# A change to a kernel

A Trainium2 kernel in raw Bass. Each change is traced through the code before it is run; then its result is given, and at the end why.

## The inputs

From the reference program:

~~~python
D_MODEL = 1024
BATCH = 1
SEQ = 256
DEPTH = 2
DEC_BATCH = 8
DEC_SEQ = 1
PAST_LEN = 1024
PAGE_SIZE = 128
N_MIXERS = 2
N_SSM_LAYERS = (DEPTH + 1) // 2
N_ATTN_LAYERS = DEPTH // 2
EPS = 1e-6
SSM_EXPAND = 2
SSM_D_INNER = SSM_EXPAND * D_MODEL
SSM_HEAD_DIM = 64
SSM_HEADS = SSM_D_INNER // SSM_HEAD_DIM
SSM_GROUPS = 4
SSM_HEADS_PER_GROUP = SSM_HEADS // SSM_GROUPS
SSM_D_STATE = 128
CONV_WIDTH = 4
SSD_CHUNK = 128
SSM_CONV_DIM = SSM_D_INNER + 2 * SSM_GROUPS * SSM_D_STATE
SSM_IN_DIM = SSM_D_INNER + SSM_CONV_DIM + SSM_HEADS
DT_MIN = 0.001
DT_MAX = 0.1
ATTN_PATTERNS = ((128, 1), (512, 4), (2048, 16))
N_ATTN_GROUPS = len(ATTN_PATTERNS)
ATTN_HEAD_DIM = 64
ATTN_HEADS = D_MODEL // ATTN_HEAD_DIM
ATTN_WIDTH = ATTN_HEADS * ATTN_HEAD_DIM
ATTN_BLOCK = 128
ATTN_SCALE = ATTN_HEAD_DIM ** -0.5
N_EXPERT_GROUPS = 4
EXPERTS_PER_GROUP = 8
TOP_K_INNER = 2
D_EXPERT = 512
kernel_name = 'hybrid_ssd_dilated_swa_hmoe_step'
~~~

The reference program's inputs, by name, type and shape:

~~~text
x_prompt: float32 [1, 256, 1024]
x_sample: float32 [8, 1, 1024]
state_conv: float32 [1, 8, 3, 3072]
state_ssm: float32 [1, 8, 32, 64, 128]
cache_kv_w128: float32 [1, 8, 128, 2, 16, 64]
cache_kv_w512: float32 [1, 8, 512, 2, 16, 64]
cache_kv_w2048: float32 [1, 8, 1024, 2, 16, 64]
norm_mix: float32 [2, 1024]
norm_ffn: float32 [2, 1024]
norm_final: float32 [1024]
ssm_in_proj: float32 [1, 1024, 5152]
ssm_conv_w: float32 [1, 4, 3072]
ssm_conv_b: float32 [1, 3072]
ssm_dt_bias: float32 [1, 32]
ssm_a_log: float32 [1, 32]
ssm_d: float32 [1, 32]
ssm_norm: float32 [1, 2048]
ssm_out_proj: float32 [1, 2048, 1024]
attn_qkv: float32 [1, 1024, 9216]
attn_out: float32 [1, 1024, 1024]
moe_route_group: float32 [2, 1024, 4]
moe_route_expert: float32 [2, 4, 1024, 8]
moe_w_gate_up: float32 [2, 4, 8, 1024, 1024]
moe_w_down: float32 [2, 4, 8, 512, 1024]
~~~

## The kernel

This version passes the check below. Parts that the changes do not touch are left out, as marked.

~~~python
from contextlib import ExitStack
import concourse.bass as bass
from concourse import mybir
ALU = mybir.AluOpType
ACT = mybir.ActivationFunctionType
F32 = mybir.dt.float32
I32 = mybir.dt.int32
AX = mybir.AxisListType.X
P = 128
D = 1024
DT = D // P
TP = 256
NS = 8
T = TP + NS
ROWS = (P, P, NS)
EPS = 1e-6
DI = 2 * D
HD = 64
SH = DI // HD
SG = 4
N = 128
CD = DI + 2 * SG * N
CW = 4
CT = CD // P
XT_TILES = DI // P
TPG = XT_TILES // SG
IN_DIM = DI + CD + SH
PADW = CW - 1
SAMP0 = PADW + TP
# ... lines 30 to 35 stand in the diff
NGRP = len(PATTERNS)
KEYS = [min(w, PAST) // dil for w, dil in PATTERNS]
SCALE = HD ** -0.5
NEG = -1.0e30
EG = 4
# ... lines 41 to 43 left out
SLOTS = 64
# ... lines 45 to 54 left out
def bass_hybrid_step(nc, a, outs):
    (y_p, y_s, conv_p, conv_s, ssm_p, ssm_s, kv0_p, kv0_s, kv1_p, kv1_s, kv2_p, kv2_s) = outs
    kv_p = (kv0_p, kv1_p, kv2_p)
    kv_s = (kv0_s, kv1_s, kv2_s)
    caches = (a["cache_kv_w128"], a["cache_kv_w512"], a["cache_kv_w2048"])
    with ExitStack() as ctx:
        ctx.enter_context(nc.allow_non_contiguous_dma("short per-head vectors"))
        def sb(name, shape, dt=F32):
            return ctx.enter_context(nc.sbuf_tensor(name, shape, dt))
        def sem(name):
            return ctx.enter_context(nc.semaphore(name))
        ring = sb("ring", [P, RING, CH])
        X = sb("X", [P, 3, D])
        hT = sb("hT", [P, DT, T])
        ident = sb("ident", [P, P])
        upper = sb("upper", [P, P])
        strict = sb("strict", [P, P])
        ones = sb("ones", [P, P])
# ... lines 73 to 84 left out
        bank = [ctx.enter_context(nc.psum_tensor(f"bank{i}", [P, 512], F32)) for i in range(8)]
        class Area:
            def __init__(self, at=0):
                self.at = at
            def __call__(self, *shape):
                n = 1
                for s in shape:
                    n *= s
                v = arena[:, self.at:self.at + n]
                self.at += n
                assert self.at <= ARENA, self.at
                if len(shape) == 2:
                    return v.rearrange("p (a b) -> p a b", b=shape[1])
                if len(shape) == 3:
                    return v.rearrange("p (a b c) -> p a b c", b=shape[1], c=shape[2])
                if len(shape) == 4:
                    return v.rearrange("p (a b c d) -> p a b c d", b=shape[1], c=shape[2], d=shape[3])
                return v
# ... lines 103 to 109 left out
        conv_out = m(CT, T)
# ... lines 111 to 114 left out
        dA_tok = m(3, SH)
        cs_tok = m(2, SH)
        w_tok = m(2, SH)
        b_tok = m(2, SG * N)
        d_col = m(16)
        head_v = m(8)
        d_row = m(16)
        dAe = m(XT_TILES, NS)
        ysum = m(T)
        after_vec = m.at
# ... lines 125 to 132 left out
        xdt = m(2, TPG * P)
        xw = m(2, TPG * P)
        seg = m(2, 512)
        cbm = m(3, P)
# ... lines 137 to 149 stand in the diff
        cwrow = m(P)
        m = Area(0)
        xn_m = m(3, D)
        csr = m(CD)
# ... lines 154 to 175 left out
        gfin = m(D)
# ... lines 177 to 179 left out
        yT = qT
        V_in = Area(m.at)(2, NGRP, D)
# ... lines 182 to 187 left out
        mask = m(NGRP, 3 * P)
# ... lines 189 to 192 left out
        prod = m(NGRP, DT * NS)
        vTs = m(NGRP, DT * NS)
        O_st = m(5, 2, AH)
        M_, Mn, L_, al, rs = (O_st[:, i, :, :] for i in range(5))
# ... lines 197 to 202 stand in the diff
        y_s1 = K_in.rearrange("p a n -> p (a n)")[:, 1152:1344].rearrange("p (g c) -> p g c", g=NGRP)
        y_s2 = K_in.rearrange("p a n -> p (a n)")[:, 1344:1408]
        same = K_in.rearrange("p a n -> p (a n)")[:, 1408:1536]
        loads = [[sem(f"weights{l}_landed{i}") for i in range(RING)] for l in range(2)]
# ... lines 207 to 213 stand in the diff
        s_achain = sem("scalar_step")
# ... lines 215 to 222 left out
        n_xn = sem("norm_rows")
# ... lines 224 to 241 left out
        s_tkv = sem("scan_tokens_ready")
# ... lines 243 to 246 left out
        s_csb = sem("cs_broadcast")
        s_seg = sem("segments")
        s_dec = sem("decays")
        s_M = sem("scores_ready")
        s_yp = sem("scan_products")
        s_E = sem("offset_decay")
        s_y = sem("scan_rows")
        s_Sp = sem("state_products")
        s_S1 = sem("state_copied")
        s_So = sem("state_ready")
        s_Sst = [sem(f"state_stored{i}") for i in range(2)]
        s_dtk = sem("decode_rows_pe")
        s_dcv = sem("decode_rows_ready")
# ... lines 260 to 268 stand in the diff
        s_zs = sem("z_silu")
# ... lines 270 to 275 left out
        s_ot = sem("out_transposed")
# ... lines 277 to 280 left out
        m_ex = sem("router_exps")
# ... lines 282 to 288 stand in the diff
                self.cm = sem(f"shares_built{l}")
# ... lines 290 to 310 left out
        kvst = sem("kv_stored")
        h_s = sem("head_scores")
        h_m = sem("head_masked")
# ... lines 314 to 318 left out
        h_o = sem("head_output")
# ... lines 320 to 323 left out
        c_p = sem("sample_softmax_pe")
        c_v = sem("sample_softmax_vector")
# ... lines 326 to 340 stand in the diff
        def _(sp):
            def chunk_used(n):
                if n < 6:
# ... lines 344 to 349 stand in the diff
                dn = a["moe_w_down"][l].rearrange("g e (k p) n -> (g e) p k n", p=P)
                def chunk(j, pair, e):
                    slot = (MOE_SLOT[l] + j) % RING
                    half = slice((j // 2) * DE, (j // 2 + 1) * DE)
                    if j < 4:
                        sp.wait_ge(s.gu, pair * 2 + (j // 2 + 1))
                        src = gu[bass.ds(e + j % 2, 1), :, :, half]
                    else:
                        sp.wait_ge(s.dn, pair * 2 + (j - 3))
                        src = dn[bass.ds(e + (j - 4), 1)]
# ... lines 360 to 365 stand in the diff
                with sp.Fori(0, rounds) as r:
                    with sp.Fori(1, PAIRS) as q:
                        for j in range(6):
                            chunk(j, r * PAIRS + q, q * 2)
                    with sp.If(r + 1 < rounds):
                        for j in range(6):
# ... lines 372 to 379 stand in the diff
                    c = in_cols[n]
                    src = w_in[:, :, c:c + 512]
                    dst = ring[:, n % RING, :].rearrange("p (k n) -> p k n", k=DT)
                else:
                    c = (n - 10) * 256
# ... lines 385 to 390 stand in the diff
            for n in range(ATT_CHUNKS):
                slot = (STREAM_SLOT[1] + n) % RING
                if n < RING:
                    free = moes[0].gu if n < 4 else moes[0].dn
                    sp.wait_ge(free, rounds * NE + 1 + (n // 2 if n < 4 else n - 4))
                else:
                    sp.wait_ge(q_p, 4 * (n - RING + 1))
                if n < ATT_CHUNKS - 2:
                    g, j = n // 6, n % 6
                    c = (3 * g + 2 - j // 2) * D + (j % 2) * 512
                    src = qkv[:, :, c:c + 512]
                else:
                    c = (n - ATT_CHUNKS + 2) * 512
# ... lines 404 to 410 stand in the diff
        @block.gpsimd
        def _(pool):
            steps = [0]
            def link(ins):
                steps[0] += 1
                ins.then_inc(s_pchain, 1)
                pool.wait_ge(s_pchain, steps[0])
            def router_weights(l):
                pool.wait_ge(s_xa, 12 * l + 6)
                pool.dma_start(wr[:, :, 0:EG],
                               a["moe_route_group"][l].rearrange("(k p) g -> p k g", p=P)).then_inc(m_wr, 16)
# ... lines 422 to 438 stand in the diff
            pool.affine_select(out=ident[:, :], in_=ones[:, :], compare_op=ALU.is_equal, fill=0.0, base=0,
                               pattern=[[-1, P]], channel_multiplier=1).then_inc(s_const, 1)
            pool.affine_select(out=upper[:, :], in_=ones[:, :], compare_op=ALU.is_ge, fill=0.0, base=0,
                               pattern=[[1, P]], channel_multiplier=-1).then_inc(s_const, 1)
            pool.affine_select(out=strict[:, :], in_=ones[:, :], compare_op=ALU.is_gt, fill=0.0, base=0,
                               pattern=[[1, P]], channel_multiplier=-1).then_inc(s_const, 1)
            link(pool.affine_select(out=half[:, :], in_=ones[0:2, :], compare_op=ALU.is_ge, fill=0.0, base=0,
                                    pattern=[[1, P]], channel_multiplier=-HD))
            pool.affine_select(out=half[:, :], in_=half[:, :], compare_op=ALU.is_ge, fill=0.0, base=HD - 1,
                               pattern=[[-1, P]], channel_multiplier=HD).then_inc(s_const, 1)
            pool.iota(slot_no[:, :], [[1, SLOTS]], base=0, channel_multiplier=0,
                      allow_small_or_imprecise_dtypes=True).then_inc(s_const, 1)
# ... lines 451 to 456 left out
            for i, ct in enumerate(tile_order):
# ... lines 458 to 465 left out
                pool.tensor_copy(newc[:, ct, 0:PADW], raws[:, i % RAWS, TP:TP + PADW]).then_inc(s_nc, 1)
# ... lines 467 to 471 left out
            for t in range(XT_TILES):
                pool.wait_ge(s_So, t + 1)
                pool.dma_start(ssm_p[0, 0, 2 * t:2 * t + 2].rearrange("h p n -> (h p) n"),
# ... lines 475 to 499 stand in the diff
                link(pool.memset(mask[:, g, :], 0.0))
                for c0, c1, base in ((0, P, 0), (P, 3 * P, P)):
                    v_ = mask[:, g, c0:c1]
                    link(pool.affine_select(out=v_, in_=v_, compare_op=ALU.is_ge, fill=NEG, base=base,
                                            pattern=[[-1, c1 - c0]], channel_multiplier=1))
                    if g == 0:
                        link(pool.affine_select(out=v_, in_=v_, compare_op=ALU.is_ge, fill=NEG, base=P - base,
# ... lines 507 to 515 stand in the diff
                    n = KEYS[g]
                    if u >= 2:
                        pool.wait_ge(k_r, u - 1)
                    pool.dma_start(K_in[0:n, u % 2, :], cache_rows(g, b, 0)).then_inc(k_l[u % 2], 16)
            for g in range(NGRP):
# ... lines 521 to 524 left out
                pool.dma_start(kv_p[g][0, 0].rearrange("(c p) w h d -> p c (w h d)", p=P),
                               KV[:, lo:2, :, :].rearrange("p c w d -> p c (w d)")).then_inc(kvst, 16)
# ... lines 527 to 542 stand in the diff
                return pe.transpose(out, in_, ident[0:in_.shape[0], 0:in_.shape[0]])
            def norm(k, xn):
                pe.wait_ge(n_xn, 3 * (k + 1))
# ... lines 546 to 551 left out
            def moe(l):
# ... lines 553 to 640 left out
                for t, r in enumerate(ROWS):
                    for q in range(2):
                        j = 2 * t + q
                        if j >= 2:
# ... lines 645 to 658 stand in the diff
                    ct = 12 * q + c
                    mm = transpose(bank[5 + q][:, c * w:(c + 1) * w], csr[0:w, ct * P:(ct + 1) * P])
# ... lines 661 to 688 left out
            pe.wait_ge(s_tkv, 4)
# ... lines 690 to 696 left out
            for c in range(2):
# ... lines 698 to 703 stand in the diff
                    pe.wait_ge(s_So, TPG * g)
                for c in range(2):
                    for j in range(TPG):
                        mm = transpose(bank[6 + c][:, j * P:(j + 1) * P], conv_out[:, TPG * g + j, c * P:(c + 1) * P])
                    mm.then_inc(s_xtp, 1)
                pe.wait_ge(s_xdt, 2 * g + 2)
                Bg, Cg = conv_out[:, 16 + g, :], conv_out[:, 20 + g, :]
                for j, (cj, ci) in enumerate(((0, 0), (1, 1), (0, 1))):
                    mm = pe.matmul(bank[6][:, j * P:(j + 1) * P], Bg[:, cj * P:(cj + 1) * P], Cg[:, ci * P:(ci + 1) * P],
                                   start=True, stop=True)
# ... lines 714 to 729 stand in the diff
                    else:
                        pe.wait_ge(s_y, t - 1)
                    for h in range(2):
                        pe.matmul(yb[h * HD:(h + 1) * HD, 3 * P:4 * P],
# ... lines 734 to 944 left out
            mm.then_inc(c_p, 1)
            pe.wait_ge(c_v, 6 + NGRP)
            at = 0
            for g in range(NGRP):
                transpose(bank[6][0:KEYS[g], g * P:(g + 1) * P], p_s[:, at:at + KEYS[g]])
                mm = pe.matmul(bank[2][:, g * DT * NS:(g + 1) * DT * NS], PHp[:, g, :], fold[:, :],
                               start=True, stop=True)
                at += KEYS[g]
# ... lines 953 to 968 stand in the diff
# ... lines 969 to 989 left out
        def _(act):
# ... lines 991 to 999 left out
            def moe(l):
# ... lines 1001 to 1008 left out
                with act.Fori(0, rounds * PAIRS) as it:
# ... lines 1010 to 1016 left out
                    act.activation(CmT[:, :], bank[1][:, 0:T], ACT.Copy).then_inc(s.cpt, 1)
# ... lines 1018 to 1020 left out
# ... lines 1021 to 1026 stand in the diff
            act.wait_ge(s_dtp, 1)
            act.activation(spt[0:SH, 0, :], bank[4][0:SH, 0:T], ACT.Identity, bias=head_v[0:SH, 0:1]).then_inc(s_dtz, 1)
            act.activation(head_v[0:SH, 2:3], head_v[0:SH, 1:2], ACT.Exp).then_inc(s_dtz, 1)
            act.wait_ge(s_dte, 1)
            act.activation(spt[0:SH, 2, :], spt[0:SH, 1, :], ACT.Exp, scale=-1.0).then_inc(s_dtz, 1)
            for i in range(CT + 2):
                if i < CT:
# ... lines 1034 to 1040 left out
                    act.activation(raws[:, i % RAWS, PADW:PADW + TP], b[:, 0:TP], ACT.Copy).then_inc(s_raw, 1)
# ... lines 1042 to 1055 left out
                act.activation(newr[0:11, q % 2, :], bank[5 + q % 2][0:11, :], ACT.Copy).then_inc(s_nrw, 1)
# ... lines 1057 to 1064 stand in the diff
                    act.wait_ge(s_y, t - 1)
                act.activation(Et[:, t % 2, :], bank[4 + t % 2][:, 3 * P:4 * P], ACT.Exp).then_inc(s_E, 1)
# ... lines 1067 to 1069 left out
                act.activation(hout[:, t % 2, :], bank[7][:, N:2 * N], ACT.Copy).then_inc(s_S1, 1)
            act.wait_ge(s_dtk, 2)
            act.activation(dAe[:, :, :], bank[4][:, 0:XT_TILES * NS].rearrange("p (t b) -> p t b", b=NS),
                           ACT.Exp).then_inc(s_dcv, 1)
# ... lines 1074 to 1196 left out
        def _(v):
            steps = [0]
            def link(ins):
                steps[0] += 1
                ins.then_inc(s_chain, 1)
                v.wait_ge(s_chain, steps[0])
# ... lines 1203 to 1227 left out
            def moe(l):
# ... lines 1229 to 1290 left out
                def slots(col):
                    for t in range(3):
                        ins = v.tensor_tensor(Pm[:, t, :, :], slot_no[:, :].unsqueeze(1).to_broadcast([P, 2, SLOTS]),
                                              bc(rk[:, t, col].unsqueeze(2), 2, SLOTS), ALU.is_equal)
                    ins.then_inc(s.peq, 1)
                def shares(col):
                    for t in range(3):
                        ins = v.tensor_tensor(Cm[:, t, :, :], Pm[:, t, :, :],
# ... lines 1299 to 1305 left out
                def add(n):
# ... lines 1307 to 1313 left out
                with v.Fori(0, rounds * PAIRS) as it:
# ... lines 1315 to 1321 left out
                    add(it)
                    tokens(it + 1)
                add(rounds * PAIRS)
                v.wait_ge(s.acc, rounds * (8 * PAIRS) + 9)
# ... lines 1326 to 1332 stand in the diff
            norm(0, xn_m, gmix(0))
# ... lines 1334 to 1355 left out
            for i, ct in enumerate(tile_order):
# ... lines 1357 to 1362 left out
                for w in range(1, CW):
                    c = cwcol[:, w * CT + ct:w * CT + ct + 1]
                    ins = v.scalar_tensor_tensor(out=acc, in0=r[:, w:w + CONV], scalar=c, in1=acc,
# ... lines 1366 to 1371 left out
            v.tensor_copy(dt_tok[:, 0:2, :], bt[:, 0, 0:2, :]).then_inc(s_tkv, 1)
            v.tensor_copy(dt_tok[0:NS, 2, :], bt[0:NS, 0, 2, :]).then_inc(s_tkv, 1)
            v.tensor_copy(dA_tok[:, 0:2, :], bt[:, 1, 0:2, :]).then_inc(s_tkv, 1)
            v.tensor_copy(dA_tok[0:NS, 2, :], bt[0:NS, 1, 2, :]).then_inc(s_tkv, 1)
# ... lines 1376 to 1378 left out
            v.tensor_tensor(w_tok[:, :, :], bt[:, :, 1, :], cs_tok[:, :, :], ALU.subtract).then_inc(s_tkv, 1)
            v.wait_ge(s_tk, 3)
            for c in range(2):
                v.tensor_copy(b_tok[:, c, :], bank[2 + c][:, :]).then_inc(s_tkv, 1)
            v.memset(ysum[:, 0:4], 0.0).then_inc(s_tkv, 1)
            v.wait_ge(s_achain, 1)
# ... lines 1385 to 1392 stand in the diff
                    v.wait_ge(s_xtp, 2 * g + c + 1)
                    xv = xdt[:, c, :].rearrange("p (h d) -> p h d", d=HD)
                    link(v.tensor_tensor(xv, bank[6 + c][:, :].rearrange("p (h d) -> p h d", d=HD),
                                         dt_tok[:, c, hs].unsqueeze(2).to_broadcast([P, 2 * TPG, HD]), ALU.mult))
# ... lines 1397 to 1400 left out
                for j in range(2):
                    v.tensor_tensor(cbm[:, j, :], bank[6][:, j * P:(j + 1) * P], upper[:, :], ALU.mult).then_inc(s_cbm, 1)
# ... lines 1403 to 1431 stand in the diff
            v.wait_ge(s_dcv, 3)
            eye8 = ident[0:NS, 0:NS].unsqueeze(2).to_broadcast([NS, NS, N])
            def rows_to_diagonal(j, g):
                r = sb_rows[0:NS, j * 512 + g * N:j * 512 + (g + 1) * N].unsqueeze(1).to_broadcast([NS, NS, N])
                v.tensor_tensor(diagm[0:NS, :, :], r, eye8, ALU.mult).then_inc(s_cbp, 1)
            for t in range(XT_TILES):
                g = t // TPG
                if t % TPG == 0:
                    if g >= 1:
                        v.wait_ge(s_op, 2 * t)
# ... lines 1442 to 1448 left out
                    for q in range(2):
# ... lines 1450 to 1468 stand in the diff
            for t in range(XT_TILES):
                v.tensor_tensor(conv_out[:, t, :], conv_out[:, t, :], zT[:, t, :], ALU.mult).then_inc(s_g, 1)
# ... lines 1471 to 1473 left out
            v.tensor_scalar(ss[:, 0:3], ss[:, 0:3], 1.0 / DI, EPS, ALU.mult, ALU.add).then_inc(s_gs, 1)
            v.wait_ge(s_gq, 2)
            link(v.reciprocal(rstd[:, 0:3], rstd[:, 0:3]))
            for t, r in enumerate(ROWS):
                for q in range(2):
                    v.wait_ge(s_ot, 2 * t + q + 1)
# ... lines 1480 to 1561 left out
            for c in range(2):
                o = O[:, c, :].rearrange("p (h d) -> p h d", d=HD)
                v.tensor_tensor(o, o, bc(L_[:, c, :].unsqueeze(2), AH, HD), ALU.mult).then_inc(o_n, 1)
            v.wait_ge(c_p, 1)
            v.wait_ge(k_r, NS * NGRP)
            v.tensor_copy(same[:, :], bank[7][:, 0:P]).then_inc(c_v, 1)
            n_keys = sum(KEYS) + NGRP
            v.wait_ge(c_p, 2)
            link(v.tensor_reduce(s_st[:, 0:1], bank[7][:, 0:n_keys], AX, ALU.max))
            v.tensor_scalar(s_st[:, 1:2], s_st[:, 0:1], -SCALE, None, ALU.mult).then_inc(c_v, 1)
            v.wait_ge(c_a, 1)
            link(v.reciprocal(s_st[:, 3:4], s_st[:, 2:3]))
            v.tensor_scalar(p_s[:, 0:n_keys], p_s[:, 0:n_keys], s_st[:, 3:4], None, ALU.mult).then_inc(c_v, 1)
            v.wait_ge(c_v, NGRP + 3)
# ... lines 1576 to 1596 stand in the diff
            moe(1)
            v.wait_ge(n_ss, 15)
# ... lines 1599 to 1608 stand in the diff
       "moe_w_gate_up", "moe_w_down"]
OUTS = [(1, TP, D), (NS, 1, D), (1, 1, PADW, CD), (1, NS, PADW, CD), (1, 1, SH, HD, N), (1, NS, SH, HD, N),
        (1, 1, 128, 2, AH, HD), (1, NS, 1, 2, AH, HD), (1, 1, TP, 2, AH, HD), (1, NS, 1, 2, AH, HD),
# ... lines 1612 to 1626 left out
~~~

## The check

Each version is built for the chip and then run in the instruction-level simulator with its race detector on. The run must end, and the outputs must be finite and agree with the reference within bounds. A version can fail by a data race, a semaphore race, a deadlock, NaN or inf, wrong values, a read of memory that it has not written, or a refusal by the build. The simulator fills memory that was never written with NaN and refuses most reads of bytes that still belong to an earlier tile.

## Change 1, to the kernel above

~~~diff
--- before.py
+++ after.py
@@ -30,6 +30,7 @@
 RAW = SAMP0 + CW * NS
 CONV = RAW - PADW
 RAWS = 8
+STATES = 3
 AH = 16
 PATTERNS = ((128, 1), (512, 4), (2048, 16))
 PAST = 1024
@@ -137,13 +138,13 @@
         Et = m(2, P)
         y1 = m(2, P)
         hout = m(2, P)
+        st_in = m(STATES, NS, N)
+        st_y = m(NS, N)
+        dtx = m(TPG * P)
+        m = Area(after_vec)
         sb_rows = m(2 * SG * N)
         diagm = m(NS, N)
         Cb = m(NS, N)
-        st_in = m(2, 4, N)
-        st_y = m(4, N)
-        dtx = m(TPG * P)
-        eyes = m(NS)
         m = Area(conv_end)
         dtw = m(DT, SH)
         vrow = m(P)
@@ -197,6 +198,9 @@
         xn_a = Area(2 * DT * T)(3, D)
         fold = sb("fold", [P, DT * NS])
         s_st = sb("s_st", [P, 8])
+        quarter = sb("quarter", [P, 4])
+        own_head = mask.rearrange("p g k -> p (g k)")[:, 0:512]
+        y_own = mask.rearrange("p g k -> p (g k)")[:, 512:1024]
         p_s = K_in.rearrange("p a n -> p (a n)")[:, 0:384]
         pTs = K_in.rearrange("p a n -> p (a n)")[:, 384:768].rearrange("p (g c) -> p g c", g=NGRP)
         PHp = K_in.rearrange("p a n -> p (a n)")[:, 768:1152].rearrange("p (g c) -> p g c", g=NGRP)
@@ -207,7 +211,6 @@
         s_ld = loads[0]
         s_xld = sem("x_landed")
         s_vld = sem("vectors_landed")
-        s_csld = sem("conv_state_landed")
         s_dtld = sem("dt_weights_landed")
         s_const = sem("constants_made")
         s_chain = sem("vector_step")
@@ -260,9 +263,9 @@
         s_cbp = sem("decode_c_pe")
         s_cbv = sem("decode_c_ready")
         s_op = sem("decode_outer")
-        s_stl = [sem(f"decode_state_landed{i}") for i in range(2)]
+        s_stl = [sem(f"decode_state_landed{i}") for i in range(STATES)]
         s_h = sem("decode_state_new")
-        s_hst = [sem(f"decode_state_stored{i}") for i in range(2)]
+        s_hst = [sem(f"decode_state_stored{i}") for i in range(STATES)]
         s_ys = sem("decode_rows_summed")
         s_zp = sem("z_projected")
         s_zc = sem("z_copied")
@@ -282,7 +285,6 @@
         m_mk = sem("token_masks")
         m_rk = sem("token_ranks")
         m_R = sem("rounds_known")
-        m_t = sem("experts_transposed")
         class Moe:
             def __init__(self, l):
                 self.peq = sem(f"slots_built{l}")
@@ -326,15 +328,18 @@
         c_a = sem("sample_softmax_scalar")
         v_l = [sem(f"cache_values_landed{i}") for i in range(2)]
         v_p = sem("cache_values_summed")
+        y_o = sem("own_channels_masked")
         o_n = sem("rows_divided")
         o_t = sem("rows_transposed")
         o_c = sem("rows_copied")
-        s_fin = sem("final_rows")
         block = ctx.enter_context(nc.Block())
         w_in = a["ssm_in_proj"][0].rearrange("(k p) n -> p k n", p=P)
         w_out = a["ssm_out_proj"][0].rearrange("(k p) n -> p k n", p=P)
         in_cols = [2 * DI, 2 * DI + 512] + [DI + 512 * i for i in range(4)] + [512 * i for i in range(4)]
         tile_order = [16 + i for i in range(8)] + list(range(16))
+        def cache_rows(g, b, kv):
+            w, dil = PATTERNS[g]
+            return caches[g][0, b, :, kv].rearrange("(n s) h d -> s n (h d)", s=dil)[0]
         def wait_chunk(eng, n):
             eng.wait_ge(s_ld[n % RING], 16 * (n // RING + 1))
         @block.sync
@@ -344,6 +349,14 @@
                     sp.wait_ge(s_prj, 4 * (n + 1))
                 else:
                     sp.wait_ge(s_zp, 4 * (n - 5))
+            def values_in():
+                sp.wait_ge(h_o, DT * NGRP)
+                sp.wait_ge(kvst, 32 * NGRP)
+                for b in range(NS):
+                    if b >= 2:
+                        sp.wait_ge(v_p, b - 1)
+                    for g in range(NGRP):
+                        sp.dma_start(V_in[0:KEYS[g], b % 2, g, :], cache_rows(g, b, 1)).then_inc(v_l[b % 2], 16)
             def moe_stream(l):
                 s = moes[l]
                 gu = a["moe_w_gate_up"][l].rearrange("g e (k p) n -> (g e) p k n", p=P)
@@ -360,6 +373,8 @@
                     dst = ring[:, slot, :].rearrange("p (k n) -> p k n", n=src.shape[3])
                     sp.dma_start(dst, src.rearrange("o p k n -> (o p) k n")).then_inc(loads[l][slot], 16)
                 for j in range(6):
+                    if l == 1 and j == 4:
+                        values_in()
                     chunk(j, 0, 0)
                 sp.wait_ge(m_R, l + 1)
                 rounds = sp.value_load(rounds_i[0:1, 0:1], min_val=1, max_val=ROUNDS)
@@ -372,8 +387,23 @@
                             chunk(j, r * PAIRS + PAIRS, 0)
                     sp.nop()
                 return rounds
+            sp.dma_start(X[:, 0:2, :], a["x_prompt"][0].rearrange("(t p) d -> p t d", p=P)).then_inc(s_xld, 16)
+            sp.dma_start(X[0:NS, 2, :], a["x_sample"].rearrange("b s d -> (b s) d")).then_inc(s_xld, 16)
             sp.dma_start(dtw[:, :, :], w_in[:, :, IN_DIM - SH:IN_DIM]).then_inc(s_dtld, 16)
+            def states_in(t):
+                if t == 0:
+                    sp.wait_ge(s_y, 1)
+                if t >= STATES:
+                    sp.wait_ge(s_hst[t % STATES], 16 * (t // STATES))
+                    sp.wait_ge(s_ys, t - STATES + 1)
+                sp.dma_start(st_in[:, t % STATES, :, :], a["state_ssm"][0, :, 2 * t:2 * t + 2].rearrange(
+                    "b h p n -> (h p) b n")).then_inc(s_stl[t % STATES], 16)
             for n in range(SSM_CHUNKS):
+                if n >= 12:
+                    for t in (range(0, 5) if n == 12 else range(5, 9)):
+                        states_in(t)
+                if n == 0:
+                    sp.wait_ge(s_xld, 32)
                 if n >= RING:
                     chunk_used(n - RING)
                 if n < 10:
@@ -385,6 +415,8 @@
                     src = w_out[:, :, c:c + 256]
                     dst = ring[:, n % RING, :].rearrange("p (k n) -> p k n", k=16)
                 sp.dma_start(dst, src).then_inc(s_ld[n % RING], 16)
+            for t in range(9, XT_TILES):
+                states_in(t)
             rounds = moe_stream(0)
             qkv = a["attn_qkv"][0].rearrange("(k p) n -> p k n", p=P)
             wo = a["attn_out"][0].rearrange("(k p) n -> p k n", p=P)
@@ -404,7 +436,9 @@
                     src = wo[:, :, c:c + 512]
                 sp.dma_start(ring[:, slot, :].rearrange("p (k n) -> p k n", k=DT), src).then_inc(loads[1][slot], 16)
             moe_stream(1)
-            sp.wait_ge(s_fin, 3)
+            sp.dma_start(gfin[:, :], a["norm_final"].rearrange("(o d) -> o d", o=1).to_broadcast([P, D])
+                         ).then_inc(s_vld, 16)
+            sp.wait_ge(n_xn, 15)
             sp.dma_start(y_p[0].rearrange("(t p) d -> p t d", p=P), X[:, 0:2, :]).then_inc(s_out, 16)
             sp.dma_start(y_s.rearrange("b s d -> (b s) d"), X[0:NS, 2, :]).then_inc(s_out, 16)
             sp.wait_ge(s_out, 32)
@@ -422,17 +456,6 @@
                 for g in range(EG):
                     pool.dma_start(wr[:, :, EG + EPG * g:EG + EPG * (g + 1)],
                                    a["moe_route_expert"][l, g].rearrange("(k p) e -> p k e", p=P)).then_inc(m_wr, 16)
-            pool.dma_start(X[:, 0:2, :], a["x_prompt"][0].rearrange("(t p) d -> p t d", p=P)).then_inc(s_xld, 16)
-            pool.dma_start(X[0:NS, 2, :], a["x_sample"].rearrange("b s d -> (b s) d")).then_inc(s_xld, 16)
-            pool.dma_start(vrow[0:16, :], a["norm_mix"].rearrange("l (t p) -> (l t) p", p=P)).then_inc(s_vld, 16)
-            pool.dma_start(vrow[16:32, :], a["norm_ffn"].rearrange("l (t p) -> (l t) p", p=P)).then_inc(s_vld, 16)
-            pool.dma_start(vrow[32:48, :], a["ssm_norm"].rearrange("l (t p) -> (l t) p", p=P)).then_inc(s_vld, 16)
-            pool.dma_start(vrow[48:72, :], a["ssm_conv_b"].rearrange("l (t p) -> (l t) p", p=P)).then_inc(s_vld, 16)
-            pool.dma_start(cwrow[0:96, :], a["ssm_conv_w"].rearrange("l w (t p) -> (l w t) p", p=P)).then_inc(s_vld, 16)
-            pool.dma_start(head_v[0:SH, 0:1], a["ssm_dt_bias"].rearrange("l h -> h l")).then_inc(s_vld, 16)
-            pool.dma_start(head_v[0:SH, 1:2], a["ssm_a_log"].rearrange("l h -> h l")).then_inc(s_vld, 16)
-            pool.dma_start(d_row[0:2, :], a["ssm_d"].rearrange("l (t r) -> (l r) t", r=2)).then_inc(s_vld, 16)
-            pool.dma_start(csr[0:CW * NS - NS, :], a["state_conv"][0].rearrange("b w c -> (b w) c")).then_inc(s_csld, 16)
             pool.dma_start(conv_s[0, :, 0:2, :].rearrange("b w c -> b (w c)"),
                            a["state_conv"][0, :, 1:3, :].rearrange("b w c -> b (w c)")).then_inc(s_pout, 16)
             link(pool.memset(ones[:, :], 1.0))
@@ -475,25 +498,15 @@
                                hout[:, t % 2, :]).then_inc(s_Sst[t % 2], 16)
             for i in range(2):
                 pool.wait_ge(s_Sst[i], 16 * XT_TILES // 2)
-            def state(x, t, q):
-                return x[0, 4 * q:4 * q + 4, 2 * t:2 * t + 2].rearrange("b h p n -> (h p) b n")
-            for u in range(2 * XT_TILES + 1):
-                if u < 2 * XT_TILES:
-                    if u == 0:
-                        pool.wait_ge(s_y, XT_TILES)
-                    if u >= 2:
-                        pool.wait_ge(s_hst[u % 2], 16 * (u // 2))
-                        pool.wait_ge(s_ys, u - 1)
-                    pool.dma_start(st_in[:, u % 2, :, :],
-                                   state(a["state_ssm"], u // 2, u % 2)).then_inc(s_stl[u % 2], 16)
-                if u >= 1:
-                    v = u - 1
-                    pool.wait_ge(s_h, v + 1)
-                    pool.dma_start(state(ssm_s, v // 2, v % 2), st_in[:, v % 2, :, :]).then_inc(s_hst[v % 2], 16)
+            for t in range(XT_TILES):
+                pool.wait_ge(s_h, 2 * t + 2)
+                pool.dma_start(ssm_s[0, :, 2 * t:2 * t + 2].rearrange("b h p n -> (h p) b n"),
+                               st_in[:, t % STATES, :, :]).then_inc(s_hst[t % STATES], 16)
             pool.wait_ge(s_pout, 16)
             for i in range(2):
                 pool.wait_ge(s_nst[i], 16 * CT // 4)
-                pool.wait_ge(s_hst[i], 16 * XT_TILES)
+            for i in range(STATES):
+                pool.wait_ge(s_hst[i], 16 * len(range(i, XT_TILES, STATES)))
             router_weights(0)
             pool.wait_ge(s_xa, 12)
             for g in range(NGRP):
@@ -507,9 +520,6 @@
                                                 pattern=[[1, c1 - c0]], channel_multiplier=-1))
             pool.iota(pT[:, 0, 0, :, :].rearrange("p a b -> p (a b)").bitcast(I32), [[-1, 3 * P]], base=4 * P,
                       channel_multiplier=1).then_inc(s_const, 1)
-            def cache_rows(g, b, kv):
-                w, dil = PATTERNS[g]
-                return caches[g][0, b, :, kv].rearrange("(n s) h d -> s n (h d)", s=dil)[0]
             def keys_of(g):
                 for b in range(NS):
                     u = NS * g + b
@@ -527,16 +537,19 @@
                 pool.dma_start(kv_s[g][0].rearrange("b s w h d -> b (s w h d)"),
                                kv_s_rows[0:NS, :]).then_inc(kvst, 16)
             keys_of(NGRP - 1)
-            pool.wait_ge(h_o, DT * NGRP)
-            pool.wait_ge(kvst, 32 * NGRP)
-            for b in range(NS):
-                if b >= 2:
-                    pool.wait_ge(v_p, b - 1)
-                for g in range(NGRP):
-                    pool.dma_start(V_in[0:KEYS[g], b % 2, g, :], cache_rows(g, b, 1)).then_inc(v_l[b % 2], 16)
+            pool.wait_ge(h_m, 2 * DT * NGRP)
+            link(pool.memset(own_head, 0.0))
+            own = own_head.rearrange("p (t h d) -> p t h d", t=4, h=2)
+            for c in range(2):
+                for q in range(2):
+                    link(pool.affine_select(out=own, in_=own, compare_op=ALU.not_equal, fill=1.0,
+                                            base=-(64 * c + 32 * q + 4 * q), pattern=[[-1, 4], [-8, 2], [0, HD]],
+                                            channel_multiplier=1))
+            link(pool.affine_select(out=quarter[:, :], in_=ones[:, 0:4], compare_op=ALU.is_ge, fill=0.0, base=0,
+                                    pattern=[[-32, 4]], channel_multiplier=1))
+            pool.affine_select(out=quarter[:, :], in_=quarter[:, :], compare_op=ALU.is_ge, fill=0.0, base=31,
+                               pattern=[[32, 4]], channel_multiplier=-1).then_inc(s_const, 1)
             router_weights(1)
-            pool.dma_start(gfin[:, :], a["norm_final"].rearrange("(o d) -> o d", o=1).to_broadcast([P, D])
-                           ).then_inc(s_vld, 16)
         @block.tensor
         def _(pe):
             def transpose(out, in_):
@@ -645,14 +658,14 @@
                             pe.wait_ge(s_xa, 12 * l + 6 + j - 1)
                         for d in range(4):
                             mm = transpose(bank[j % 2][0:r, d * P:(d + 1) * P], accT[:, 4 * q + d, t * P:t * P + r])
-                        mm.then_inc(m_t, 1)
+                        mm.then_inc(s_ot, 1)
             pe.wait_ge(s_const, 8)
             pe.wait_ge(s_vld, 128)
             transpose(bank[7][:, 0:72], vrow[0:72, :])
             transpose(bank[7][:, 72:168], cwrow[0:96, :])
             pe.matmul(bank[7][:, 168:184], half[:, :], d_row[0:2, :], start=True, stop=True).then_inc(s_pvec, 1)
             norm(0, xn_m)
-            pe.wait_ge(s_csld, 16)
+            pe.wait_ge(s_vld, 144)
             w = (CW - 1) * NS
             for q in range(2):
                 for c in range(12):
@@ -698,6 +711,18 @@
                 for g in range(SG):
                     mm = transpose(bank[2 + c][:, g * N:(g + 1) * N], conv_out[:, 16 + g, c * P:(c + 1) * P])
             mm.then_inc(s_tk, 1)
+            def cs_rows(t):
+                if t < 2:
+                    pe.wait_ge(s_tkv, 8)
+                else:
+                    pe.wait_ge(s_seg, 4 * (t - 1))
+                for c in range(2):
+                    for h in range(2):
+                        mm = pe.matmul(bank[2 + t % 2][:, (2 * c + h) * P:(2 * c + h + 1) * P],
+                                       dA_tok[:, c, 2 * t + h:2 * t + h + 1].to_broadcast([P, P]), upper[:, :],
+                                       start=True, stop=True)
+                mm.then_inc(s_csb, 1)
+            cs_rows(0)
             for g in range(SG):
                 if g >= 1:
                     pe.wait_ge(s_cbm, 3 * g)
@@ -714,16 +739,8 @@
                 mm.then_inc(s_cb, 1)
                 for j in range(TPG):
                     t = TPG * g + j
-                    if t == 0:
-                        pe.wait_ge(s_tkv, 8)
-                    if t >= 2:
-                        pe.wait_ge(s_seg, 4 * (t - 1))
-                    for c in range(2):
-                        for h in range(2):
-                            mm = pe.matmul(bank[2 + t % 2][:, (2 * c + h) * P:(2 * c + h + 1) * P],
-                                           dA_tok[:, c, 2 * t + h:2 * t + h + 1].to_broadcast([P, P]), upper[:, :],
-                                           start=True, stop=True)
-                    mm.then_inc(s_csb, 1)
+                    if t + 1 < XT_TILES:
+                        cs_rows(t + 1)
                     yb = bank[4 + t % 2]
                     if t < 2:
                         pe.wait_ge(s_tkv, 8)
@@ -953,16 +970,29 @@
             mm.then_inc(c_p, 1)
             pe.wait_ge(c_a, 3)
             pe.wait_ge(o_c, 4)
+            pe.wait_ge(c_v, 7 + NGRP)
+            def own_channels(i):
+                pe.wait_ge(y_o, i + 1)
+                for t in range(4):
+                    mm = pe.matmul(bank[3][:, 16 * i + 4 * t:16 * i + 4 * t + 4], y_own[:, t * P:(t + 1) * P],
+                                   quarter[:, :], start=True, stop=True)
+                mm.then_inc(c_p, 1)
             for b in range(NS):
                 pe.wait_ge(v_l[b % 2], 48 * (b // 2 + 1))
-                for t in range(DT):
-                    c = 2 * (b * DT + t)
-                    for g in range(NGRP):
-                        n = KEYS[g]
-                        mm = pe.matmul(bank[4][:, c:c + 2], V_in[0:n, b % 2, g, t * P:(t + 1) * P],
-                                       pTs[0:n, g, t * NS + b:P:DT * NS], start=(g == 0), stop=(g == NGRP - 1))
+                if b >= 4 and b % 2 == 0:
+                    pe.wait_ge(y_o, b // 2 - 1)
+                for g in range(NGRP):
+                    n = KEYS[g]
+                    for q in range(2):
+                        r = 64 * (b % 2) + 32 * q
+                        mm = pe.matmul(bank[4 + b // 2 % 2][r:r + 2 * DT, :], pTs[0:n, g, b:P:NS],
+                                       V_in[0:n, b % 2, g, 512 * q:512 * q + 512],
+                                       start=(g == 0), stop=(g == NGRP - 1))
                 mm.then_inc(v_p, 1)
-            pe.wait_ge(c_v, 8 + NGRP)
+                if b >= 3 and b % 2:
+                    own_channels(b // 2 - 1)
+            own_channels(3)
+            pe.wait_ge(c_v, 9 + NGRP)
             for d in range(DT):
                 n = ATT_CHUNKS - 2 + d // 4
                 slot = (STREAM_SLOT[1] + n) % RING
@@ -1021,6 +1051,15 @@
                     act.wait_ge(s.dn, it * 2 + 4)
                     act.activation(ysl[:, 4:8, :], bank[3][:, :].rearrange("p (d s) -> p d s", d=4),
                                    ACT.Copy).then_inc(s.y, 1)
+            act.dma_start(vrow[0:16, :], a["norm_mix"].rearrange("l (t p) -> (l t) p", p=P)).then_inc(s_vld, 16)
+            act.dma_start(vrow[16:32, :], a["norm_ffn"].rearrange("l (t p) -> (l t) p", p=P)).then_inc(s_vld, 16)
+            act.dma_start(vrow[32:48, :], a["ssm_norm"].rearrange("l (t p) -> (l t) p", p=P)).then_inc(s_vld, 16)
+            act.dma_start(vrow[48:72, :], a["ssm_conv_b"].rearrange("l (t p) -> (l t) p", p=P)).then_inc(s_vld, 16)
+            act.dma_start(cwrow[0:96, :], a["ssm_conv_w"].rearrange("l w (t p) -> (l w t) p", p=P)).then_inc(s_vld, 16)
+            act.dma_start(head_v[0:SH, 0:1], a["ssm_dt_bias"].rearrange("l h -> h l")).then_inc(s_vld, 16)
+            act.dma_start(head_v[0:SH, 1:2], a["ssm_a_log"].rearrange("l h -> h l")).then_inc(s_vld, 16)
+            act.dma_start(d_row[0:2, :], a["ssm_d"].rearrange("l (t r) -> (l r) t", r=2)).then_inc(s_vld, 16)
+            act.dma_start(csr[0:CW * NS - NS, :], a["state_conv"][0].rearrange("b w c -> (b w) c")).then_inc(s_vld, 16)
             act.wait_ge(s_vvec, 3)
             norm(0, xn_m)
             act.wait_ge(s_vld, 128)
@@ -1057,8 +1096,10 @@
             act.wait_ge(s_tkv, 5)
             act.activation(w_tok[:, :, :], w_tok[:, :, :], ACT.Exp).then_inc(s_achain, 1)
             for t in range(XT_TILES):
-                act.wait_ge(s_seg, 4 * (t + 1))
-                act.activation(seg[:, t % 2, :], seg[:, t % 2, :], ACT.Exp).then_inc(s_dec, 1)
+                for u in ((0, 1) if t == 0 else (t + 1,)):
+                    if u < XT_TILES:
+                        act.wait_ge(s_seg, 4 * (u + 1))
+                        act.activation(seg[:, u % 2, :], seg[:, u % 2, :], ACT.Exp).then_inc(s_dec, 1)
                 act.wait_ge(s_yp, t + 1)
                 if t >= 2:
                     act.wait_ge(s_So, t - 1)
@@ -1326,7 +1367,7 @@
                 for t, r in enumerate(ROWS):
                     for q in range(2):
                         j = 2 * t + q
-                        v.wait_ge(m_t, 6 * l + j + 1)
+                        v.wait_ge(s_ot, 12 * l + 6 + j + 1)
                         xs = X[0:r, t, 512 * q:512 * q + 512]
                         v.tensor_tensor(xs, xs, bank[j % 2][0:r, :], ALU.add).then_inc(s_xa, 1)
             v.wait_ge(s_vvec, 6)
@@ -1385,8 +1426,30 @@
             v.wait_ge(s_tkv, 8)
             for i in range(2):
                 v.wait_ge(s_nst[i], 16 * CT // 4)
+            def segments(t):
+                v.wait_ge(s_csb, t + 1)
+                if t >= 2:
+                    v.wait_ge(s_yp, t - 1)
+                for c in range(2):
+                    for h in range(2):
+                        q = 2 * c + h
+                        v.tensor_scalar(seg[:, t % 2, q * P:(q + 1) * P], bank[2 + t % 2][:, q * P:(q + 1) * P],
+                                        cs_tok[:, c, 2 * t + h:2 * t + h + 1], 0.0,
+                                        ALU.subtract, ALU.min).then_inc(s_seg, 1)
+            def finish(t):
+                v.wait_ge(s_E, t + 1)
+                yb = bank[4 + t % 2]
+                v.tensor_tensor(y1[:, t % 2, :], yb[:, 2 * P:3 * P], Et[:, t % 2, :], ALU.mult)
+                link(v.scalar_tensor_tensor(out=conv_out[:, t, 0:TP], in0=conv_out[:, t, 0:TP],
+                                            scalar=d_col[:, t:t + 1], in1=yb[:, 0:TP], op0=ALU.mult, op1=ALU.add))
+                v.tensor_tensor(conv_out[:, t, P:TP], conv_out[:, t, P:TP], y1[:, t % 2, :], ALU.add).then_inc(s_y, 1)
+                v.wait_ge(s_S1, t + 1)
+                v.scalar_tensor_tensor(out=hout[:, t % 2, :], in0=bank[7][:, 0:N], scalar=Et[:, t % 2, P - 1:P],
+                                       in1=hout[:, t % 2, :], op0=ALU.mult, op1=ALU.add).then_inc(s_So, 1)
+            segments(0)
             for g in range(SG):
                 if g >= 1:
+                    finish(TPG * g - 1)
                     v.wait_ge(s_Sp, TPG * g)
                 hs = slice(2 * TPG * g, 2 * TPG * (g + 1))
                 for c in range(2):
@@ -1403,29 +1466,16 @@
                 v.tensor_copy(cbm[:, 2, :], bank[6][:, 2 * P:3 * P]).then_inc(s_cbm, 1)
                 for j in range(TPG):
                     t = TPG * g + j
-                    v.wait_ge(s_csb, t + 1)
-                    if t >= 2:
-                        v.wait_ge(s_yp, t - 1)
-                    for c in range(2):
-                        for h in range(2):
-                            q = 2 * c + h
-                            v.tensor_scalar(seg[:, t % 2, q * P:(q + 1) * P], bank[2 + t % 2][:, q * P:(q + 1) * P],
-                                            cs_tok[:, c, 2 * t + h:2 * t + h + 1], 0.0,
-                                            ALU.subtract, ALU.min).then_inc(s_seg, 1)
                     v.wait_ge(s_dec, t + 1)
                     v.wait_ge(s_cbm, 3 * g + 3)
                     sv = seg[:, t % 2, :].rearrange("p (c h i) -> p c h i", c=2, h=2)
                     v.tensor_tensor(sv, sv, cbm[:, 0:2, :].unsqueeze(2).to_broadcast([P, 2, 2, P]),
                                     ALU.mult).then_inc(s_M, 1)
-                    v.wait_ge(s_E, t + 1)
-                    yb = bank[4 + t % 2]
-                    link(v.tensor_tensor(y1[:, 0, :], yb[:, 2 * P:3 * P], Et[:, t % 2, :], ALU.mult))
-                    link(v.scalar_tensor_tensor(out=conv_out[:, t, 0:TP], in0=conv_out[:, t, 0:TP],
-                                                scalar=d_col[:, t:t + 1], in1=yb[:, 0:TP], op0=ALU.mult, op1=ALU.add))
-                    v.tensor_tensor(conv_out[:, t, P:TP], conv_out[:, t, P:TP], y1[:, 0, :], ALU.add).then_inc(s_y, 1)
-                    v.wait_ge(s_S1, t + 1)
-                    v.scalar_tensor_tensor(out=hout[:, t % 2, :], in0=bank[7][:, 0:N], scalar=Et[:, t % 2, P - 1:P],
-                                           in1=hout[:, t % 2, :], op0=ALU.mult, op1=ALU.add).then_inc(s_So, 1)
+                    if t + 1 < XT_TILES:
+                        segments(t + 1)
+                    if j >= 1:
+                        finish(t - 1)
+            finish(XT_TILES - 1)
             v.wait_ge(s_dtk, 1)
             for j in range(2):
                 v.tensor_copy(sb_rows[0:NS, j * 512:(j + 1) * 512], bank[2 + j][0:NS, :]).then_inc(s_dcv, 1)
@@ -1450,19 +1500,19 @@
                         link(v.tensor_copy(Cb[:, 4 * q:4 * q + 4, :],
                                            bank[6 + q][:, :].rearrange("p (b n) -> p b n", n=N)))
                     rows_to_diagonal(0, g)
+                st = st_in[:, t % STATES, :, :]
+                v.wait_ge(s_stl[t % STATES], 16 * (t // STATES + 1))
                 for q in range(2):
-                    u = 2 * t + q
-                    st = st_in[:, q, :, :]
-                    v.wait_ge(s_stl[q], 16 * (t + 1))
-                    link(v.tensor_tensor(st, st, dAe[:, t, 4 * q:4 * q + 4].unsqueeze(2).to_broadcast([P, 4, N]),
-                                         ALU.mult))
-                    v.wait_ge(s_op, u + 1)
-                    v.tensor_tensor(st, st, bank[6 + q][:, :].rearrange("p (b n) -> p b n", n=N),
-                                    ALU.add).then_inc(s_h, 1)
-                    v.wait_ge(s_h, u + 1)
-                    link(v.tensor_tensor(st_y[:, :, :], st, Cb[:, 4 * q:4 * q + 4, :], ALU.mult))
-                    v.tensor_reduce(ysum[:, 4 * q:4 * q + 4], st_y[:, :, :], AX, ALU.add).then_inc(s_ys, 1)
-                v.wait_ge(s_ys, 2 * t + 2)
+                    v.wait_ge(s_op, 2 * t + q + 1)
+                    for i in range(4):
+                        b = 4 * q + i
+                        ins = v.scalar_tensor_tensor(out=st[:, b, :], in0=st[:, b, :], scalar=dAe[:, t, b:b + 1],
+                                                     in1=bank[6 + q][:, i * N:(i + 1) * N], op0=ALU.mult, op1=ALU.add)
+                    ins.then_inc(s_h, 1)
+                v.wait_ge(s_h, 2 * t + 2)
+                link(v.tensor_tensor(st_y[:, :, :], st, Cb[:, :, :], ALU.mult))
+                v.tensor_reduce(ysum[:, 0:NS], st_y[:, :, :], AX, ALU.add).then_inc(s_ys, 1)
+                v.wait_ge(s_ys, t + 1)
                 link(v.scalar_tensor_tensor(out=conv_out[:, t, TP:T], in0=conv_out[:, t, TP:T], scalar=d_col[:, t:t + 1],
                                             in1=ysum[:, 0:NS], op0=ALU.mult, op1=ALU.add))
             v.wait_ge(s_zs, 1)
@@ -1576,21 +1626,30 @@
             for g in range(NGRP):
                 v.tensor_scalar(PHp[:, g, :], same[:, :], p_s[:, sum(KEYS) + g:sum(KEYS) + g + 1], None,
                                 ALU.mult).then_inc(c_v, 1)
+            v.wait_ge(o_c, 4)
+            v.memset(bank[4][:, :], 0.0)
+            v.memset(bank[5][:, :], 0.0).then_inc(c_v, 1)
             v.wait_ge(c_p, 3)
             v.wait_ge(q_vs, DT * NGRP)
             link(v.tensor_tensor(y_s1[:, :, :], bank[2][:, 0:NGRP * DT * NS].rearrange("p (g c) -> p g c", g=NGRP),
                                  vTs[:, :, :], ALU.mult))
             link(v.tensor_tensor(y_s2, y_s1[:, 0, :], y_s1[:, 1, :], ALU.add))
             link(v.tensor_tensor(y_s2, y_s2, y_s1[:, 2, :], ALU.add))
-            v.wait_ge(v_p, NS)
-            for h in range(2):
-                r = slice(h * HD, (h + 1) * HD)
-                got = bank[4][r, 0:2 * DT * NS].rearrange("p (b t h) -> p t b h", b=NS, h=2)[:, :, :, h]
-                v.tensor_tensor(yT[r, :, TP:T], got, y_s2[r, :].rearrange("p (t b) -> p t b", b=NS),
+            v.wait_ge(s_const, 10)
+            for i in range(NS // 2):
+                v.wait_ge(v_p, 2 * i + 2)
+                if i >= 1:
+                    v.wait_ge(c_p, 3 + i)
+                v.tensor_tensor(y_own, bank[4 + i % 2][:, :], own_head, ALU.mult).then_inc(y_o, 1)
+            v.wait_ge(c_p, 3 + NS // 2)
+            for q in range(2):
+                got = bank[3][:, 0:DT * NS].rearrange("p (i t c q) -> p t i c q", i=4, t=4, c=2)[:, :, :, :, q]
+                v.tensor_tensor(yT[:, 4 * q:4 * q + 4, TP:T].rearrange("p t (i c) -> p t i c", c=2), got,
+                                y_s2[:, 4 * q * NS:(4 * q + 4) * NS].rearrange("p (t i c) -> p t i c", i=4, c=2),
                                 ALU.add).then_inc(c_v, 1)
             for t, r in enumerate(ROWS):
                 for q in range(2):
-                    v.wait_ge(s_ot, 6 + 2 * t + q + 1)
+                    v.wait_ge(s_ot, 12 + 2 * t + q + 1)
                     xs = X[0:r, t, 512 * q:512 * q + 512]
                     v.tensor_tensor(xs, xs, bank[3 + q][0:r, :], ALU.add).then_inc(s_xa, 1)
             norm(3, xn_e, gffn(1))
@@ -1599,10 +1658,10 @@
             v.tensor_scalar(ss[:, 0:3], ss[:, 0:3], 1.0 / D, EPS, ALU.mult, ALU.add).then_inc(n_var, 1)
             v.wait_ge(n_std, 5)
             link(v.reciprocal(rstd[:, 0:3], rstd[:, 0:3]))
-            v.wait_ge(s_vld, 144)
+            v.wait_ge(s_vld, 160)
             for t, r in enumerate(ROWS):
                 v.scalar_tensor_tensor(out=X[0:r, t, :], in0=X[0:r, t, :], scalar=rstd[0:r, t:t + 1],
-                                       in1=gfin[0:r, :], op0=ALU.mult, op1=ALU.mult).then_inc(s_fin, 1)
+                                       in1=gfin[0:r, :], op0=ALU.mult, op1=ALU.mult).then_inc(n_xn, 1)
 INS = ["x_prompt", "x_sample", "state_conv", "state_ssm", "cache_kv_w128", "cache_kv_w512", "cache_kv_w2048",
        "norm_mix", "norm_ffn", "norm_final", "ssm_in_proj", "ssm_conv_w", "ssm_conv_b", "ssm_dt_bias", "ssm_a_log",
        "ssm_d", "ssm_norm", "ssm_out_proj", "attn_qkv", "attn_out", "moe_route_group", "moe_route_expert",
~~~

### Trace

1. The hunks, in order.
 - Arena: `STATES = 3`; `st_in` becomes (3,8,128) and `st_y` (8,128); `sb_rows`, `diagm`, `Cb` move to `Area(after_vec)`; `eyes` goes.
 - New `quarter`, with `own_head` and `y_own` laid in `mask`.
 - Semaphores: `s_csld`, `m_t`, `s_fin` go; `y_o` arrives; three each of `s_stl` and `s_hst`.
 - SP: takes the X loads, `values_in`, `states_in` and the `gfin` load.
 - ACT: takes nine small loads, all on `s_vld`, the `csr` load among them.
 - Pool: stores whole state tiles; builds `own_head` and `quarter`.
 - PE: `cs_rows` runs a tile ahead; cached values are multiplied 16 rows at a time into banks 4 and 5, then `own_channels` into bank 3.
 - ACT and vector: the scan is skewed (`segments`, `finish`).
 - Vector: decode uses a fused update; samples are gathered through `y_own`.
 - Renumbered waits on `s_ot`, `n_xn`, `s_vld`, `c_v`, `c_p`.

2. Space. After `hout`, the old list took 1024+1024+1024+1024+512+512+8 = 5128 floats. The new one takes 3072+1024+512 = 4608. The moved 3072 floats lie over earlier buffers of that area, whose first lines are left out. The vector engine first writes `sb_rows` after `finish(15)`, whose `v.wait_ge(s_S1, t + 1)` follows the last state products, so a printed overlap with `xdt`, `xw` or `seg` is past its last read. `st_in` does not overlap these names.

3. Skewed scan, does it lock? Vector: `segments(0)`; t=0 waits `s_dec` 1, multiplies, runs `segments(1)`. ACT at t=0 takes u=0 and u=1, then `s_yp` 1. Vector t=1: `s_dec` 2, `segments(2)` with `s_yp` 1, then `finish(0)`. ACT t=1 needs `s_seg` 12, given before `finish(0)`. At t=8, `segments(9)` needs `s_yp` 8, which is tile 7; its PE wait `s_y` 6 was met by `finish(5)`. At the g boundary `finish(4g-1)` precedes the wait on `s_Sp`. The last call is `finish(15)`. PE's `cs_rows(t)` waits for `s_seg` 4(t-1), so tile t-2 has left the bank. No cycle on the printed lines.

4. The dropped link on `y1`: does the last add read it early? The next instruction is linked, and the vector queue is strict FIFO, so its completion wait stands between the `y1` write and the reader. Closed by `link(v.scalar_tensor_tensor(...))`.

5. Decode states. Loads 0, 1, 2 go to slots 0, 1, 2 after `s_y` 1. Load 3 waits `s_hst[0]` 16 and `s_ys` 1; load 15 waits `s_hst[0]` 80 and `s_ys` 13. Stores per slot are 6, 5, 5, matching `len(range(i, 16, 3))`. Vector waits 16*(t//3+1), one outstanding load per slot. SP blocks at n=12 until early decode tiles finish, but chunks 12 and 13 are output weights, needed later. The fused op has one PSUM tensor and one SBUF tensor, which is legal.

6. The moved small loads. ACT issues, with no wait among them, `vrow` ×4, `cwrow`, `head_v` ×2, `d_row`: eight loads, 128. The ninth, `act.dma_start(csr[...]).then_inc(s_vld, 16)`, follows directly. PE still has `pe.wait_ge(s_vld, 128)` before `transpose(bank[7][:, 0:72], vrow[0:72, :])`, and ACT has the same wait before reading `head_v`. Can 128 be met with a load of the eight missing? Total available is 144. Seven of the eight plus `csr` give 7*16+16 = 128; partial increments of `csr` can also fill the count. The Trainium skill's DMA page says completion is not FIFO per issuing engine, and that two DMAs in flight on one semaphore can satisfy a wait before the earlier has landed. Is `csr` held back by something? It sits before ACT's `act.wait_ge(s_vvec, 3)`, so nothing holds it. Earlier `csr` had `s_csld` of its own and the 128 was the full sum. The new 128 wait can therefore be met by different increments, and `vrow`, `cwrow` or `d_row` may be read before landing.

7. Other `s_vld` waits. `pe.wait_ge(s_vld, 144)` is the full nine. `gfin` makes 160, issued only after `moe_stream(1)`, so it cannot disturb earlier waits. X uses `s_xld` 32 for two loads, which is full.

8. Merged counters. `s_ot`: 6 from the state-space output, moe(0) to 12, attention to 18, moe(1) to 24; the waits 12l+6+j+1 and 12+2t+q+1 fit. `n_xn`: four norms give 12, the final rows 15. `c_v`: the memset is 7+NGRP and the two sums make 9+NGRP. `s_const`: 8, the iota 9, `quarter` 10.

9. Sample values. `pTs[0:n, g, b:P:NS]` gives 16 columns, row k = head-half*8 + tile. The select's zero is at p = 64c+36q+t+8h, and the matmul row is 64c+32q+(4q+t)+8h, which is equal. `quarter` column 2c+q picks rows 32(2c+q) to +31. Bank 3 column 16i+4t+2c+q matches `got`. Row starts 0, 32, 64, 96 are legal column tiles. Rows not multiplied were set to 0.0. Bank 4 is reused at b=4 after `y_o` 1; `y_own` is rewritten at i=1 after `c_p` 4, and the end waits 7. `own_head` is written after `h_m` 48, when the masks are used up. Bank 3's earlier users stand in left-out lines.

10. `values_in` waits `h_o` and `kvst`. The attention weights were issued before it, so no cycle shows. `v_l` 48 per sample pair is full.

11. Weighing: arithmetic, slots and the skewed scan close. The remaining fault is at the start: the 128 wait on `s_vld` with nine loads in flight, a total that does not name which loads have landed. It is met before anything else and needs no rare path for a detector to see. The forecast is a semaphore race; the doubt is whether the detector treats loads of one queue as ordered.

Verdict before the run: it fails with a semaphore race (chance of passing: 30 in 100).

### Result

The version failed with a semaphore race.

~~~text
SemaphoreRace: PE (I-793) waits for semaphore $113 vectors_landed >= 128, which can be met by Activation (I-4477) (incremented it to 16), Activation (I-4478) (incremented it to 32), Activation (I-4479) (incremented it to 48), Activation (I-4480) (incremented it to 64), Activation (I-4481) (incremented it to 80), Activation (I-4482) (incremented it to 96), Activation (I-4483) (incremented it to 112), Activation (I-4484) (incremented it to 128) and also by Activation (I-4478) (incremented it to 32), Activation (I-4479) (incremented it to 48), Activation (I-4480) (incremented it to 64), Activation (I-4481) (incremented it to 80), Activation (I-4482) (incremented it to 96), Activation (I-4483) (incremented it to 112), Activation (I-4484) (incremented it to 128), Activation (I-4485) (incremented it to 144): on hardware the wait may pass after either.
~~~

## Trying a fix

Step 6 found it: I-793 is PE's `pe.wait_ge(s_vld, 128)`, and its second set swaps the first load, I-4477, for I-4485, the `csr` load. ACT's own 128 wait has the same slip. Waiting for all nine loads, 144, at both places needs no semaphore.

~~~diff
--- before.py
+++ after.py
@@ -661,5 +661,5 @@
                         mm.then_inc(s_ot, 1)
             pe.wait_ge(s_const, 8)
-            pe.wait_ge(s_vld, 128)
+            pe.wait_ge(s_vld, 144)
             transpose(bank[7][:, 0:72], vrow[0:72, :])
             transpose(bank[7][:, 72:168], cwrow[0:96, :])
@@ -1063,5 +1063,5 @@
             act.wait_ge(s_vvec, 3)
             norm(0, xn_m)
-            act.wait_ge(s_vld, 128)
+            act.wait_ge(s_vld, 144)
             act.wait_ge(s_dtp, 1)
             act.activation(spt[0:SH, 0, :], bank[4][0:SH, 0:T], ACT.Identity, bias=head_v[0:SH, 0:1]).then_inc(s_dtz, 1)
~~~

Nine loads give exactly 144, so no set with one missing can meet either wait. The `gfin` load, the only later increment printed, is issued by SP after `moe_stream(1)`, far behind both waits. The `csr` load waits for nothing, so no deadlock arises, and no space or semaphore is added. The risk is a second fault the first one hid, in the skewed scan, the decode states or the reused banks, or a 128 wait on a left-out line. Chance of passing: 72 in 100.

The patched version passed the check.

The run confirms that waits for 144 at both places clear the race, and that no second fault in the check lay behind it; the patched version was not run on a chip. The patch cures the fault. It gives up an overlap: PE's `vrow` transposes now wait for the `csr` load too. PE's later `pe.wait_ge(s_vld, 144)` is now redundant and could go.

## Why change 1 failed

A wait for a count proves particular loads only when no other increment can stand in for one of theirs. An increment that the wait does not count is safe when it is ordered after the wait, or after the increments that the wait counts; the increments of the `csr` load were ordered after neither. The Trainium skill's DMA page gives the ground: completion is not FIFO per issuing engine, and loads that share a semaphore can fill the count early. Before the change `csr` had `s_csld`, and `gfin` came much later. By that page a chip could read a `vrow`, `cwrow` or `d_row` row before it lands (not run).

The trace in hindsight. The forecast before the first run was right, and step 6 decided it. Steps 2, 8 and 9 rested partly on left-out lines: what lies after `after_vec`, the earlier `s_const` increments, and bank 3's earlier users. The message settles step 11's doubt about loads of one queue: the checker does not take them as completing in order. The patched version, which differs from the failing one only in the two waits, shows that the check accepts the arena, scan and decode changes.

To carry over. When a DMA load is moved onto a semaphore that other in-flight loads share, recount every wait on it. Each increment that such a wait does not count must be ordered after the wait or after the increments it counts; where one is ordered after neither, wait for a count that includes it, or give that load a semaphore of its own.
